# A change to a kernel

A Trainium2 kernel in raw Bass. Each change is traced through the code before it is run; then its result is given, and at the end why.

## The inputs

From the reference program:

~~~python
D_MODEL = 1024
BATCH = 1
SEQ = 512
DEPTH = 2
N_HEADS = 8
HEAD_DIM = 64
ATTN_WIDTH = N_HEADS * HEAD_DIM
CONV_CH = 512
CONV_K = 31
D_FF = 2816
D_PLE = 256
Q_BLOCK = 128
EPS = 1e-6
FFN_RES = 0.5
Q0 = 0
K0 = Q0 + ATTN_WIDTH
V0 = K0 + ATTN_WIDTH
F0 = V0 + ATTN_WIDTH
C0 = F0 + N_HEADS
GA0 = C0 + 2 * CONV_CH
GC0 = GA0 + D_MODEL
IN_COLS = GC0 + D_MODEL
DEPTH_2 = 4
N_MIXERS = 4
N_A = (DEPTH_2 + 3) // 4
N_B = (DEPTH_2 + 2) // 4
N_C = (DEPTH_2 + 1) // 4
N_D = DEPTH_2 // 4
NEG_INF = -1e30
SSM_WIDTH = D_MODEL
SSM_GROUP = 16
SSM_GROUPS = SSM_WIDTH // SSM_GROUP
SSM_STATE = 64
DT_MIN = 1e-3
DT_MAX = 1e-1
SWA_HEADS = D_MODEL // HEAD_DIM
SWA_KV_HEADS = SWA_HEADS // 8
SWA_WIDTH = SWA_HEADS * HEAD_DIM
WINDOW = 128
REL_BUCKETS = 32
REL_MAX_DIST = 128
MLA_HEADS = 16
MLA_NOPE = 64
MLA_ROPE = 32
MLA_V = 64
MLA_KV_RANK = 256
MLA_Q_RANK = 768
MLA_WIDTH = MLA_HEADS * MLA_V
ROPE_BASE = 10000.0
SGU_WIDTH = D_MODEL
SGU_CHUNK = 128
SGU_GROUPS = 16
def setup_inputs(seed=0):
    out = dict(first_inputs(seed))
    for name, value in second_inputs(seed + 1).items():
        if name != "x":
            out[name + "_2"] = value
    return out
def setup_inputs(seed=0):
    import zlib
    import numpy as np
    out = dict(_drawn_inputs(seed))
    spreads = {}
    factors = {}
    for name, (base, spread) in spreads.items():
        noise = np.random.default_rng([zlib.crc32(name.encode()), seed]).standard_normal(out[name].shape)
        drawn = base * np.exp(spread * noise) if base else spread * noise
        out[name] = __import__('jax').numpy.asarray(drawn.astype(out[name].dtype))
    for name, factor in factors.items():
        out[name] = (out[name] * factor).astype(out[name].dtype)
    return out
~~~

## The kernel

This version passes the check below. Parts that the changes do not touch are left out, as marked.

~~~python
import collections
from contextlib import ExitStack, contextmanager
import concourse.bass as bass
import numpy as np
from concourse import mybir
F32 = mybir.dt.float32
F32R = mybir.dt.float32r
BF16 = mybir.dt.bfloat16
I32 = mybir.dt.int32
ALU = mybir.AluOpType
ACT = mybir.ActivationFunctionType
AX = mybir.AxisListType
# ... lines 13 to 18 left out
SEQ = 512
D = 1024
DC = D // P
# ... lines 22 to 24 left out
CONV_CH, CONV_K = 512, 31
CC = CONV_CH // P
FF = 2816
FC = FF // P
PLE = 256
GROUP, GROUPS, STATE = 16, 64, 64
ST = GROUPS * STATE // P
TC = 8
NC = SEQ // TC
# ... lines 34 to 43 left out
        self.sem = handle
# ... lines 45 to 51 left out
        self.sem = handle
        self.n = 0
        self.loop = None
        self.last = None
    def value(self):
        return self.n if self.loop is None else self.loop[0] * self.loop[1] + self.n
    def next(self):
        self.n += 1
        self.last = (self.sem, self.value())
        return self.sem, 1
    def gives(self, sem, value):
        self.last = (sem, value)
# ... lines 64 to 66 left out
        self.last = (self.sem, self.value())
# ... lines 68 to 72 left out
        self.last = (self.sem, self.n)
# ... lines 74 to 82 left out
class Machine:
    def __init__(self, nc, ctx):
        self.nc, self.ctx = nc, ctx
        sem = lambda n: Signal(ctx.enter_context(nc.semaphore(n)))
        self.raw_ready = [ctx.enter_context(nc.semaphore(f"raw_ready{i}")) for i in range(RAW_SLOTS)]
# ... lines 88 to 90 left out
        self.acc_free = [ctx.enter_context(nc.semaphore(f"acc_free{i}")) for i in range(2)]
# ... lines 92 to 95 left out
        self.root = sem("root")
        self.vec = Order(ctx.enter_context(nc.semaphore("vec_order")))
        self.sca = Order(ctx.enter_context(nc.semaphore("sca_order")))
# ... lines 99 to 118 left out
        self.T2 = sb("T2", [P, SEQ])
# ... lines 120 to 123 left out
        self.ps = ctx.enter_context(nc.psum_tensor("ps", [P, 8, SEQ], F32))
    def sb(self, name, shape, dt=F32, ctx=None):
        return (ctx or self.ctx).enter_context(self.nc.sbuf_tensor(name, shape, dt))
class Step:
    def sync(self, e): pass
    def scalar(self, e): pass
    def gpsimd(self, e): pass
    def vector(self, e): pass
    def tensor(self, e): pass
# ... lines 133 to 136 left out
class Gemm(Step):
    needs = ()
    def __init__(self, m, iters, tiles, vec_per_iter=0, rhs_ready=0, splits=0, squares=0, root=None):
        self.m, self.iters, self.body, self.vper = m, iters, tiles, vec_per_iter
        self.rhs_ready, self.root = rhs_ready, root
# ... lines 142 to 158 left out
        self.s0 = m.splits.reserve(iters * splits)
# ... lines 160 to 172 left out
    def sync(self, e):
        m = self.m
        with repeat(e, self.iters) as i:
            j = 0
            for t in self.body:
                for src, k, _ in t.units:
# ... lines 179 to 181 left out
                    parts = src(i) if t.loads > 1 else [src(i)]
# ... lines 183 to 189 left out
    def gpsimd(self, e):
        m = self.m
        with repeat(e, self.iters) as i:
            j = 0
            for t in self.body:
                for src, k, _ in t.units:
# ... lines 196 to 204 left out
        last = self.u0 + self.nu * self.iters
# ... lines 206 to 236 left out
    def tensor(self, e):
        m = self.m
        assert self.root is None or self.iters == 1
        for sem, value in self.needs:
            e.wait_ge(sem, value)
        with repeat(e, self.iters) as i:
            for t, n, j, a in self.walk():
# ... lines 244 to 248 left out
                for x, (src, k, k0) in enumerate(t.units):
# ... lines 250 to 269 left out
    def vector(self, e):
# ... lines 271 to 273 left out
        with repeat(e, self.iters) as i:
            if self.iters > 1:
                m.vec.enter(i, self.vper)
                if self.splits_per:
                    m.vec.last = (m.splits.sem, self.s0 + i * self.splits_per)
                elif self.squares_per:
                    m.vec.last = (m.squares.sem, self.q0 + i * self.squares_per)
            self.si = self.qi = 0
            for t, n, j, a in self.walk():
                b = self.bank(n)
                e.wait_ge(m.unit_done.sem, self.unit(i, j + len(t.units)) + 1)
                self.i, self.freed = i, (m.acc_free[b], self.free(i, n) + 1)
                self.a = self.a0 + a + i * self.na
                ps = m.ps[0:t.cols, b, :]
                if t.act is not None:
                    ga = self.a0 + a
                    e.wait_ge(m.act_out.sem, self.a - 1)
                    pre = m.PRE[0:t.cols, ga % 2, :]
                    ins = t.pre(e, i, pre, ps) if t.pre else e.tensor_tensor(pre, ps, m.R[0:t.cols, :], ALU.mult)
                    ins.then_inc(m.acc_free[b], 1)
# ... lines 294 to 299 stand in the diff
                    t.vec(self, e, i, ps)
                self.vector_tail(e, i, n)
            assert self.si == self.splits_per and self.qi == self.squares_per, (self.si, self.qi)
# ... lines 303 to 308 stand in the diff
        pass
    def vector_tail(self, e, i, n):
        pass
    def gpsimd_tail(self, e, i, j):
        pass
    def scalar_tail(self, e, i, n):
        pass
    def sync_tail(self, e, i, j):
        pass
    def frees(self):
        self.m.vec.last = self.freed
        return self.freed[0], 1
    def split(self, e, high, low, src):
        v = self.m.vec
        e.wait_ge(*v.last)
        e.tensor_copy(high, src).then_inc(*v.next())
        e.wait_ge(*v.last)
        self.si += 1
        e.tensor_tensor(low, src, high.bitcast(F32), ALU.subtract).then_inc(*v.gives(self.m.splits.sem, self.s0 + self.i * self.splits_per + self.si))
    def split_gain(self, e, high, low, src, gain):
        v = self.m.vec
        e.wait_ge(*v.last)
        e.tensor_scalar(high, src, gain, None, ALU.mult).then_inc(*v.next())
        e.wait_ge(*v.last)
        self.si += 1
        e.scalar_tensor_tensor(low, src, gain, high.bitcast(F32), ALU.mult, ALU.subtract).then_inc(*v.gives(self.m.splits.sem, self.s0 + self.i * self.splits_per + self.si))
    def square(self, e, src):
        m, v = self.m, self.m.vec
        e.wait_ge(*v.last)
        e.tensor_tensor(m.SQ[:], src, src, ALU.mult).then_inc(*v.next())
# ... lines 339 to 389 left out
class Thread:
# ... lines 391 to 400 left out
    def go(self, engine, e, n=None):
# ... lines 402 to 404 left out
        if n is None:
            for _ in self.begun[engine]:
                pass
# ... lines 408 to 469 left out
class Flips(Step):
    def __init__(self, m, groups, needs=(), splits=0, squares=0, tiles_out=True):
        self.m, self.groups, self.needs = m, groups, list(needs)
        self.b = m.flips.reserve(len(groups))
        self.s0, self.splits_n = m.splits.reserve(splits), splits
# ... lines 475 to 480 left out
        for sem, value in self.needs:
# ... lines 482 to 500 left out
class VectorStep(Step):
    def __init__(self, m, body, asks=(), splits=0, squares=0, root=None, needs=()):
# ... lines 503 to 505 left out
        self.s0, self.splits_n = m.splits.reserve(splits), splits
        self.root = root
# ... lines 508 to 523 left out
        for sem, value in self.needs:
# ... lines 525 to 533 left out
        self.m.vec.last = (self.m.ask.sem, self.a0 + self.asked)
# ... lines 535 to 540 left out
class Renorm(Step):
    def __init__(self, m, gain, next_gain, y):
        self.m, self.gain, self.next_gain, self.y = m, gain, next_gain, y
        n = 0 if next_gain is None else DC
        self.root = m.next_root or Root(m, D)
# ... lines 546 to 551 left out
        self.s0 = m.splits.reserve(n)
        self.u0 = m.square_used.reserve(DC - 1 if n else 0)
    def squared(self, c):
        m = self.m
        return (m.SQ[:], m.T2[:], m.FUN[:, 0, :], m.FUN[:, 1, :])[c % 4]
# ... lines 557 to 573 left out
    def vector(self, e):
        m, v = self.m, self.m.vec
        self.root.vector(e)
        def low(c):
            e.wait_ge(m.x_high.sem, self.h0 + c + 1)
            e.scalar_tensor_tensor(m.UL[:, c, :], m.X[:, c, :], self.next_gain(c), m.UH[:, c, :].bitcast(F32),
                                   ALU.mult, ALU.subtract).then_inc(*v.gives(m.splits.sem, self.s0 + c + 1))
# ... lines 581 to 601 left out
class Chunked:
    squared = Renorm.squared
    def __init__(self, m, gain):
# ... lines 605 to 607 left out
        self.h0, self.s0 = m.x_high.reserve(n), m.splits.reserve(n)
# ... lines 609 to 617 left out
    def low(self, e, c):
        if self.gain is not None:
# ... lines 620 to 622 left out
            e.scalar_tensor_tensor(m.UL[:, c, :], m.X[:, c, :], self.gain(c), m.UH[:, c, :].bitcast(F32),
                                   ALU.mult, ALU.subtract).then_inc(*v.gives(m.splits.sem, self.s0 + c + 1))
# ... lines 625 to 634 left out
class Attention(Step):
    def __init__(self, m, buf, heads, q, k, v, out, scale, bias=None, mask=None, sink=None,
# ... lines 637 to 645 left out
        self.s0, self.splits_n = m.splits.reserve(splits), splits
# ... lines 647 to 650 left out
        for sem, value in self.needs:
# ... lines 652 to 734 left out
    def scalar(self, e):
        m, B = self.m, self.buf
        for x in range(self.n + 2):
            if x < self.n:
# ... lines 739 to 744 left out
                src = m.ps[:, 2 + x % 2, 0:kk] if self.bias is None else B.S[:, x % 3, 0:kk]
                if self.sink is not None:
                    e.activation(B.ES[:, c:c + 1], self.sink(h), ACT.Exp, bias=B.NM[:, c:c + 1], scale=self.scale)
                e.activation(B.S[:, x % 3, 0:kk], src, ACT.Exp, bias=B.NM[:, c:c + 1], scale=self.scale,
# ... lines 749 to 758 left out
class Heads(Thread):
# ... lines 760 to 791 left out
        for sem, value in self.needs:
# ... lines 793 to 854 left out
    def values(self, e, h, n, x):
        pass
# ... lines 857 to 958 left out
        self.turn, self.to, self.ready = turn, to, ready
# ... lines 960 to 982 left out
class Buf:
    pass
# ... lines 985 to 1015 left out
def build(nc, out, a):
    with ExitStack() as ctx:
        m = Machine(nc, ctx)
        sem = lambda n: Signal(ctx.enter_context(nc.semaphore(n)))
# ... lines 1020 to 1024 left out
        m.decayed, m.gated = sem("decayed"), sem("gated")
# ... lines 1026 to 1034 left out
        param_in = [ctx.enter_context(nc.semaphore(f"param_in{i}")) for i in range(5)]
        x_in = [ctx.enter_context(nc.semaphore(f"x_in{i}")) for i in range(TT)]
        const_in = ctx.enter_context(nc.semaphore("const_in"))
        ple_in = ctx.enter_context(nc.semaphore("ple_in"))
        params_set = ctx.enter_context(nc.semaphore("params_set"))
        stored = ctx.enter_context(nc.semaphore("stored"))
# ... lines 1041 to 1052 left out
        B = Buf()
# ... lines 1054 to 1065 left out
        with ExitStack() as ph:
            G = sb("G", [P, 2 * DC, SEQ], F32, ph)
            Y = sb("Y", [P, CC, SEQ], F32, ph)
            with ExitStack() as sub:
                YP = sb("YP", [P, CC, SEQ], F32, sub)
                QKV = sb("QKV", [P, 3 * CC, SEQ], F32, sub)
                CA = sb("CA", [P, CC, SEQ + CONV_K - 1], F32, sub)
# ... lines 1073 to 1080 left out
        with ExitStack() as ph:
            UF, ZG = sb("UF", [P, DC, SEQ], F32, ph), sb("ZG", [P, DC, SEQ], F32, ph)
            with ExitStack() as sub:
                U2 = sb("U2", [P, ST, 2, NC], F32, sub)
                MT = sb("MT", [P, 2, 2 * 4, P], F32, sub)
                BB, CC_ = sb("BB", [P, 2, ST, GROUP], F32, sub), sb("CC_", [P, 2, ST, GROUP], F32, sub)
                PW = sb("PW", [P, 2, ST, TC + 1], F32, sub)
# ... lines 1088 to 1090 left out
                KONST = sb("KONST", [P, 4 + GROUP], F32, sub)
                BD = sb("BD", [P, 2, 4, 2 * GROUP], F32, sub)
                with ExitStack() as raw:
                    BRAW_, CRAW_ = sb("BRAW", [P, 2, SEQ], F32, raw), sb("CRAW", [P, 2, DC * P], F32, raw)
                PB = sb("PB", [P, 2, 4, TC, GROUP], F32, sub)
                CA_ = sb("CA_", [P, 2, 2, 4, TC + 1, GROUP], F32, sub)
                L1 = sb("L1", [P, 2, 4, P], F32, sub)
                D16 = sb("D16", [P, DC, GROUP], F32, sub)
# ... lines 1099 to 1147 left out
        class Start(Step):
# ... lines 1149 to 1160 left out
            def gpsimd(self, e):
                e.sem_inc(m.low_ready.sem, RAW_SLOTS)
                r = 0
                for s, n in enumerate(n_stage):
                    done = 0
                    while done < n:
# ... lines 1167 to 1170 left out
                        if arg.startswith("conv_w"):
                            src = a["conv_w"][int(arg[-1])].rearrange("j (c p) -> (j c) p", p=P)
                        elif arg == "lam_re" or arg == "lam_im":
                            src = a[f"a_{arg}_2"][0].rearrange("(t g) s -> t (g s)", g=2)
# ... lines 1175 to 1179 left out
                        else:
                            src = a[arg]
                            if len(src.shape) == 1:
                                src = src.rearrange("(r p) -> r p", p=P)
                            else:
                                src = src.rearrange("l (r p) -> (l r) p", p=P)
                        e.dma_start(STAGE[done:done + k, s, :], src[first:first + k, :]).then_inc(param_in[s], 16)
# ... lines 1187 to 1231 left out
        u_ready = m.splits.total
# ... lines 1233 to 1235 left out
        def ffn(l, w_in, w_out, next_gain):
            nonlocal u_ready
            wi, wo = chunks(w_in[l]), chunks(w_out[l])
            def pair_of_tiles(first):
                tiles = []
                for p in range(2):
                    def b_vec(g, e, i, ps, p=p):
# ... lines 1243 to 1246 left out
                        e.tensor_tensor(m.T2[:], m.T[:], m.FUN[:, (g.a0 + p) % 2, :], ALU.mult).then_inc(*v.next())
                        g.split(e, at(HH, i * 2 + (first * 2 + p)), at(HL, i * 2 + (first * 2 + p)), m.T2[:])
                    for half in range(2):
                        src = lambda i, o=half * FF + first * 2 * P + p * P: wi[:, :, bass.ds(i * 2 * P + o, P)]
                        tiles.append(Tile([(src, DC, 0)], U,
# ... lines 1252 to 1254 left out
            g1 = Gemm(m, 1, pair_of_tiles(0), rhs_ready=u_ready, splits=2, root=m.next_root or Root(m, D))
            m.next_root = None
            add(g1)
            add(Gemm(m, FC // 2 - 1, pair_of_tiles(1), vec_per_iter=4, rhs_ready=u_ready, splits=2))
# ... lines 1259 to 1267 left out
            g2 = Gemm(m, DC // 2, tiles, vec_per_iter=4, rhs_ready=g1.s0, splits=2, squares=2)
            add(g2)
            u_ready = g2.s0
        def mixer(l):
            nonlocal u_ready
# ... lines 1273 to 1285 left out
            for c in range(CC):
                def first_half(g, e, i, ps, c=c):
# ... lines 1288 to 1291 left out
                    dst = CA[:, c, CONV_K - 1:]
                    e.tensor_tensor(dst, m.T[:], m.FUN[:, (g.a0 + c) % 2, :], ALU.mult).then_inc(*v.next())
# ... lines 1294 to 1297 left out
            add(Gemm(m, 1, tiles, rhs_ready=u_ready, root=Root(m, D)))
# ... lines 1299 to 1306 left out
            def product(k):
                return (m.T[:], m.T2[:], m.FUN[:, 0, :], m.FUN[:, 1, :])[k % 4]
            class Conv(Thread):
# ... lines 1310 to 1314 left out
                def vector(self, e):
                    for i in range(CC):
                        y = Y[:, i, :]
                        for j in range(DVE_TAPS):
                            src = CA[:, i, j:j + SEQ]
                            wj = gcol(f"conv_w{l}", i + j * CC)
                            e.wait_ge(*v.last)
                            if j == 0:
                                e.tensor_scalar(y, src, wj, gcol("conv_b", i + l * CC), ALU.mult, ALU.add).then_inc(*v.next())
                            else:
                                e.scalar_tensor_tensor(y, src, wj, y, ALU.mult, ALU.add).then_inc(*v.next())
# ... lines 1326 to 1336 left out
                def scalar(self, e):
                    e.wait_ge(m.vec_mark.sem, glu_mark)
                    for i in range(CC):
                        for k in range(SIDE):
# ... lines 1341 to 1343 left out
                            dst = product(k) if k > 0 else YP[:, i, :]
                            e.activation(dst, CA[:, i, j:j + SEQ], ACT.Copy, scale=gcol(f"conv_w{l}", i + j * CC)).then_inc(m.tap_product.sem, 1)
# ... lines 1346 to 1359 left out
            def keep(dst, scale):
                def vec(g, e, i, ps):
                    if scale == 1.0:
                        e.tensor_tensor(dst, ps, m.R[:], ALU.mult).then_inc(*g.frees())
                    else:
                        e.scalar_tensor_tensor(dst, ps, scale, m.R[:], ALU.mult, ALU.mult).then_inc(*g.frees())
# ... lines 1366 to 1369 left out
            add(Woven(m, tiles, [conv_part_of(5)], rhs_ready=u_ready))
# ... lines 1371 to 1430 left out
            add(Woven(m, tiles, [conv_part_of(8), (prep, {"tensor": TT, "vector": 8, "scalar": 8})], rhs_ready=u_ready))
# ... lines 1432 to 1446 left out
            add(Woven(m, [Tile([(lambda i, c=c: w[:, :, GA0 + c * P:GA0 + (c + 1) * P], DC, 0)], U, vec=stay(c)) for c in range(2 * DC)],
                      [conv_part_of(17), (att, {"tensor": n_att, "vector": n_att, "scalar": n_att})], rhs_ready=u_ready))
            gates_done = m.tiles
            gated0 = m.gated.reserve(4)
# ... lines 1451 to 1469 left out
            class ConvOut(Thread):
                def __init__(self, m):
# ... lines 1472 to 1474 left out
                    self.s0 = m.splits.reserve(CC)
# ... lines 1476 to 1499 left out
            def attn_part(c):
                def f(g, e, i, ps):
                    e.wait_ge(m.gated.sem, gated0 + c // 4 + 1)
                    e.tensor_tensor(G[:, c, :], ps, G[:, c, :], ALU.mult).then_inc(*g.frees())
                return f
            def conv_part(c):
                def f(g, e, i, ps):
                    e.wait_ge(m.gated.sem, gated0 + 2 + c // 4 + 1)
                    e.wait_ge(*v.last)
                    e.tensor_tensor(m.T2[:], ps, G[:, DC + c, :], ALU.mult).then_inc(*g.frees())
                    e.wait_ge(*v.last)
                    e.tensor_tensor(m.T2[:], G[:, c, :], m.T2[:], ALU.add).then_inc(*v.next())
                    g.split(e, MH[:, c, :], ML[:, c, :], m.T2[:])
                return f
            class Attended(Woven):
                def scalar_tail(self, e, i, n):
                    if n < 4:
                        if n == 0:
                            m.wait_tiles(e, gates_done)
                        e.activation(G[:, 4 * n:4 * n + 4, :], G[:, 4 * n:4 * n + 4, :], ACT.Sigmoid).then_inc(m.gated.sem, 1)
# ... lines 1520 to 1525 left out
            mg = Gemm(m, 1, [Tile([(lambda i, c=c: wc[:, :, c * P:(c + 1) * P], CC, CC)], U, vec=conv_part(c)) for c in range(DC)],
                      rhs_ready=co.s0 - CC, splits=DC)
            add(mg)
            wo = chunks(a["w_out"][l])
            g2 = Gemm(m, 2, [Tile([(lambda i, c=c: wo[:, :, bass.ds(i * UNIT * P + c * P, P)], DC, 0)], (MH, ML),
                                  vec=lambda g, e, i, ps, c=c: g.residual(e, i * UNIT + c, ps, 1.0, gcol("g_ff2", i * UNIT + c + l * DC)))
                             for c in range(UNIT)], vec_per_iter=8, rhs_ready=mg.s0, splits=UNIT, squares=UNIT)
            add(g2)
            u_ready = g2.s0
        def ple(l):
            nonlocal u_ready
# ... lines 1537 to 1580 left out
            add(Gate(m, 1, [Tile([(lambda i, c=c: wg[:, :, c * P:(c + 1) * P], DC, 0)], U,
                                 act=lambda e, i, pre, fun, c=c: e.activation(G[:, c, :], pre, ACT.Sigmoid))
                            for c in range(DC)], rhs_ready=u_ready, root=Root(m, D)))
# ... lines 1584 to 1611 left out
            add(Proj(m, 1, [Tile([(lambda i, c=c: wp[:, :, c * P:(c + 1) * P], 2, 0)], (PH, PL), vec=proj(c)) for c in range(DC)], rhs_ready=fl.s0))
            add(Close())
            m.next_root = total
            u_ready = st.s0
# ... lines 1616 to 1622 left out
        class Load(Step):
# ... lines 1624 to 1632 left out
            def issue(self, e):
                for sem, value in self.need:
                    e.wait_ge(sem, value)
                for dst, src, sem in self.pairs:
                    e.dma_start(dst, src).then_inc(sem, 16)
        def norm_into_x(gain, next_gain, y=None):
            nonlocal u_ready
            st = Renorm(m, gain, next_gain, y)
            u_ready = st.s0
            add(st)
            m.chunk_root = ChunkRoot(m, st) if next_gain is not None else None
        def scaled(dst):
            def vec(g, e, i, ps):
                e.tensor_tensor(dst(i), ps, m.R[:], ALU.mult).then_inc(*g.frees())
# ... lines 1647 to 1668 left out
        def s5_load():
            BRAW = [BRAW_[:, n, :].rearrange("p (t h) -> p t h", h=GROUP) for n in range(2)]
# ... lines 1671 to 1678 left out
        def s5_params(raw):
# ... lines 1680 to 1682 left out
            S = lambda n: SP_[:, n, :]
            DT, MAG, CO, SI, FR, MAG8, T0, FRE, FIM, A, Bb, Cc_ = [S(n) for n in range(12)]
            i2 = lambda x: x.rearrange("p (t h) -> p t h", h=GROUP)
# ... lines 1686 to 1688 left out
            def ts(e, o, x, s1, s2, op0, op1):
                ins = e.tensor_scalar(o, x, s1, s2, op0, op1) if s2 is not None else e.tensor_scalar(o, x, s1, None, op0)
                ins.then_inc(*v.next())
                e.wait_ge(*v.last)
            def stt(e, o, x, s1, y, op0, op1):
                e.scalar_tensor_tensor(o, x, s1, y, op0, op1).then_inc(*v.next())
# ... lines 1695 to 1708 left out
            class Params(Thread):
# ... lines 1710 to 1747 left out
                def outputs(self, e, g):
                    n, c0 = divmod(g, 2)
                    e.wait_ge(m.flips.sem, self.b + g + 1)
                    bank = m.ps[:, 4 + (self.b + g) % 2, :].rearrange("p (t g h) -> p t g h", g=2, h=GROUP)
                    for x in range(2):
                        r = slice(HD * x, HD * x + HD)
                        dst = CC_[r, n, 16 * c0:16 * c0 + 16, :]
                        ins = e.tensor_copy(dst, bank[r, :, x, :]) if n == 0 else e.tensor_scalar(dst, bank[r, :, x, :], -1.0, None, ALU.mult)
                        ins.then_inc(*v.next()) if x == 0 else ins.then_inc(*v.gives(m.flip_free.sem, self.b + g + 1))
                def vector(self, e):
# ... lines 1758 to 1771 left out
                    for k in range(6):
                        e.tensor_scalar(SEED[:, 0, k, :], FR, float(TC << k), None, ALU.mult).then_inc(*v.next())
# ... lines 1774 to 1806 left out
                    T1, T2_ = i2(m.T[:]), i2(m.T2[:])
# ... lines 1808 to 1822 left out
                    for k in (2, 4):
                        times(e, rab(0, k, 2 * k), rab(1, k, 2 * k), [rab(n, 0, k) for n in range(2)],
                              [seed(n, k // 2).to_broadcast([P, 2, k, ST]) for n in range(2)], half(m.T[:], k), half(m.T2[:], k))
# ... lines 1826 to 1830 left out
                    bc = lambda x: x.unsqueeze(2).to_broadcast([P, ST, GROUP])
                    e.wait_ge(s5_in, raw_in)
                    e.wait_ge(*v.last)
                    times(e, BB[:, 0, :, :], BB[:, 1, :, :], [bc(FRE), bc(FIM)], BRAW, T1, T2_)
                    e.wait_ge(*v.last)
                    yield
                    for g in range(2, 4):
                        self.outputs(e, g)
                        yield
                    e.wait_ge(*v.last)
                    e.memset(BD[:], 0.0).then_inc(*v.next())
                    e.memset(MT[:], 0.0).then_inc(*v.next())
                    e.memset(HS[:, :, :, 0:1], 0.0).then_inc(*v.next())
                    e.memset(DEC[:, :, 0:1], 0.0).then_inc(*v.next())
                    e.tensor_tensor(D16[:], PV[:, col["a_d"]:col["a_d"] + DC].unsqueeze(2).to_broadcast([P, DC, GROUP]),
                                    KONST[:, 4:4 + GROUP].unsqueeze(1).to_broadcast([P, DC, GROUP]), ALU.mult).then_inc(*v.next())
                    e.wait_ge(*v.last)
                    e.sem_inc(m.vec_mark.sem, 1)
            m.s5 = MAG8, times, mark_params
            return Params(m)
        def s5():
# ... lines 1852 to 1859 stand in the diff
                behind = 1
                splits0 = None
                def __init__(self, m):
                    super().__init__(m)
                    self.s0 = m.splits.reserve(DC)
                def sync(self, e):
                    def store_u(c):
                        e.wait_ge(u_staged.sem, c + 1)
                        e.dma_start(u_dram[c], stage(c)).then_inc(u_stored, 16)
                    def load_u(c):
                        e.wait_ge(u_stored, 16 * (c + 1))
                        for r in range(TC):
                            src = u_dram[c].rearrange("(g h) (s c) -> s h g c", h=GROUP, s=TC)[TC - 1 - r]
                            e.dma_start(U2[GROUP * r:GROUP * (r + 1), 4 * c:4 * c + 4, :, :].rearrange("p t g c -> p (t g) c"), src).then_inc(u2_in[c], 16)
                    def store_rows(k):
                        e.wait_ge(rows_out.sem, k + 1)
                        e.dma_start(k_dram[k], KROW[:]).then_inc(rows_stored, 16)
                    def load_mix(k):
                        e.wait_ge(rows_stored, 16 * (k + 1))
                        if k >= 2:
                            e.wait_ge(y_made.sem, k - 1)
                        for r in range(TC):
                            src = k_dram[k].rearrange("(g h) x -> h g x", h=GROUP)[:, :, 0:GROUP * (r + 1)]
# ... lines 1883 to 1898 stand in the diff
                        yield
                        if c in (2, 5):
                            store_rows(c // 3)
                            yield
                        if c in (3, 6):
                            load_mix(c // 3 - 1)
                            yield
                        load_u(c)
                        yield
                    for k in range(1, DC + 1):
                        if 2 <= k < DC:
                            store_rows(k)
                            yield
                            load_mix(k)
                            yield
                        store_y(k - 1)
                        yield
                        load_y(k - 1)
                        yield
                def tensor(self, e):
                    half = lambda g: slice(HD * g, HD * g + HD)
                    for k in range(DC + 1):
                        if k < DC:
# ... lines 1922 to 1933 left out
                            for t in range(4):
                                for n in range(2):
                                    e.matmul(m.ps[32 * t:32 * t + 32, 6, 0:P], BD[:, n, t, :],
                                             CA_[:, k % 2, n, t, 0:TC, :].rearrange("p s h -> p (s h)"), start=(n == 0), stop=False,
                                             skip_group_check=True)
                            e.matmul(m.ps[:, 6, 0:GROUP], m.IDENT[:], D16[:, k, :], start=False, stop=True, skip_group_check=True).then_inc(rows_made.sem, 1)
                            yield
                        if k >= 1:
                            x = k - 1
                            e.wait_ge(states_ready.sem, k)
                            e.wait_ge(mix_in_[x % 2], 16 * TC * (x // 2 + 1))
                            if x > 0:
                                e.wait_ge(y_out.sem, x)
                            out_ = lambda t, g, o: m.ps[half(o), 4 + g, t * NC:(t + 1) * NC]
                            for t in range(4):
                                for g in range(2):
                                    for o in range(2):
                                        e.matmul(out_(t, g, o), MT[:, x % 2, 2 * t + g, half(o)], U2[:, 4 * x + t, g, :], start=True,
# ... lines 1952 to 1960 left out
                        if k < DC:
                            e.wait_ge(inputs_ready.sem, k + 1)
                            e.wait_ge(u2_in[k], 16 * TC)
                            if k > 0:
                                e.wait_ge(states_ready.sem, k)
                            for n in range(2):
                                for t in range(4):
                                    for g in range(2):
                                        ins = e.matmul(m.ps[half(g), 7, (4 * n + t) * NC:(4 * n + t + 1) * NC], L1[:, n, t, half(g)],
                                                       U2[:, 4 * k + t, g, :], start=True, stop=True)
                            ins.then_inc(ends_made.sem, 1)
                            yield
                def scalar(self, e):
                    for k in range(DC + 1):
                        if k < DC:
# ... lines 1976 to 1980 left out
                            for x in range(2):
                                r = slice(HD * x, HD * x + HD)
                                ins = e.activation(BD[r, :, :, GROUP * x:GROUP * x + GROUP], BB[r, :, t0, :], ACT.Copy)
# ... lines 1984 to 1986 left out
                            yield
                            e.wait_ge(rows_flipped.sem, k + 1)
                            if k > 0:
                                e.wait_ge(ends_made.sem, k)
                            for n in range(2):
                                ins = e.activation(L1[:, n, :, :].rearrange("p t x -> p (t x)"), m.ps[:, 2 + n, :], ACT.Copy)
                            ins.then_inc(inputs_ready.sem, 1)
                            yield
                            e.wait_ge(rows_made.sem, k + 1)
                            if k > 0:
                                e.wait_ge(rows_stored, 16 * k)
                            e.activation(KROW[:], m.ps[:, 6, 0:P], ACT.Copy).then_inc(rows_out.sem, 1)
                            yield
                        if 1 <= k < DC:
                            e.wait_ge(states_ready.sem, k)
                            e.activation(DEC[:, :, 1:], MAG8[:, t0].unsqueeze(2).to_broadcast([P, 4, NC - 1]), ACT.Copy).then_inc(decays_made.sem, 1)
                        if k >= 1:
                            e.wait_ge(y_made.sem, k)
                            for g in range(2):
# ... lines 2006 to 2011 stand in the diff
                    e.wait_ge(*v.last)
                    power = lambda lo, n_: [PW[:, n, t0, lo:lo + n_].unsqueeze(3).to_broadcast([P, 4, n_, GROUP]) for n in range(2)]
                    wide = lambda x, n_: [x[:, n, t0, :].unsqueeze(2).to_broadcast([P, 4, n_, GROUP]) for n in range(2)]
                    if k > 0:
                        e.wait_ge(rows_flipped.sem, k)
                    times(e, PB[:, 0], PB[:, 1], power(0, TC), wide(BB, TC), TA, TB)
                    e.wait_ge(*v.last)
                    e.sem_inc(inputs_made.sem, 1)
                    yield
                    if k >= 1:
                        self.turns(e, k - 1)
                        yield
                    if k >= 2:
                        e.wait_ge(y_made.sem, k - 1)
                    e.tensor_copy(CA_[:, k % 2, :, :, 0, :], CC_[:, :, t0, :]).then_inc(*v.next())
                    re, im = CA_[:, k % 2, 0, :, 1:, :], CA_[:, k % 2, 1, :, 1:, :]
                    p, c = power(1, TC), wide(CC_, TC)
                    e.tensor_tensor(re, p[0], c[0], ALU.mult).then_inc(*v.next())
                    e.tensor_tensor(TA, p[1], c[1], ALU.mult).then_inc(*v.next())
# ... lines 2031 to 2041 left out
                def turns(self, e, x):
# ... lines 2043 to 2047 left out
                    square8 = lambda h: (m.T, m.T2)[h][:, 0:4 * NC].rearrange("p (t y b) -> p t y b", y=8, b=8)
                    times(e, turn(0), turn(1), far, near, square8(0), square8(1))
                    e.wait_ge(*v.last)
                def states(self, e, x):
                    two = lambda y: y.rearrange("p (n c) -> p n c", n=2)
                    A, Bq = two(m.T[:]), two(m.T2[:])
# ... lines 2054 to 2087 left out
                            yield from self.tables(e, k)
                        if k == DC:
                            self.turns(e, k - 1)
                        if k >= 1:
                            yield from self.states(e, k - 1)
                        for c in {6: (0, 1, 2, 3), 7: (4,), 8: (5, 6, 7)}.get(k, ()):
                            self.chunk(e, c)
                            yield
                def chunk(self, e, c):
                    e.wait_ge(chan_in[c], 16)
                    times_ = lambda y: y.rearrange("p (c s) -> p c s", s=TC)
                    self.split(e, times_(m.UH[:, c, :]), times_(m.UL[:, c, :]), UF[:, c, :].rearrange("p (s c) -> p c s", s=TC))
            def staged(c):
                def f(g, e, i, ps):
                    if c >= 4:
                        e.wait_ge(u_stored, 16 * (c - 3))
                    by_step = lambda y: y.rearrange("p (c s) -> p s c", s=TC)
                    e.tensor_tensor(stage(c).rearrange("p (s c) -> p s c", s=TC), by_step(ps), by_step(m.R[:]), ALU.mult).then_inc(*g.frees())
                    e.wait_ge(*v.last)
                    e.sem_inc(u_staged.sem, 1)
# ... lines 2108 to 2123 stand in the diff
                    if j == 2:
                        rel_load.issue(e)
                    if j == 6:
                        e.wait_ge(m.flip_free.sem, rel.b + 1)
                        e.dma_start(skew, BROW[:]).then_inc(skewed, 16)
                    if j == 7:
                        e.wait_ge(skewed, 16)
                        e.dma_start(BIAS[:], bass.AP(skew.tensor, 0, [[1, P], [3 * P, SWA_HEADS], [1, 2 * P]])).then_inc(skewed, 16)
                def tensor_tail(self, e, i, n):
                    if n == 2:
                        rel.tensor(e)
                def vector_tail(self, e, i, n):
                    if n == 2:
                        rel.vector(e)
            add(RestOfChunks(cu))
            silu0 = silu_done.reserve(4)
            class Gates(Step):
                def scalar(self, e):
                    m.wait_tiles(e, z_done)
# ... lines 2143 to 2154 stand in the diff
                return f
            rel_load = Load([(RELB[0:32, :], a["rel_bias_2"], swa_in), (RELB[32:33, :], a["c_masked"], swa_in), (HOT[:], a["c_hot"], swa_in), (FLIP[:], a["c_flip"], swa_in),
                             (SINK[:], a["b_sinks_2"][0].partition_broadcast(P), swa_in)])
            def rel_pe(e, bank):
                e.wait_ge(swa_in, 80)
                return e.matmul(bank[0:SWA_HEADS, 0:3 * P], RELB[:], HOT[:], start=True, stop=True)
            def rel_vec(g, e, bank):
                e.wait_ge(*v.last)
                e.tensor_scalar(BROW[:], bank[0:SWA_HEADS, 0:3 * P], 8.0, None, ALU.mult).then_inc(*g.frees())
                e.wait_ge(*v.last)
                e.wait_ge(swa_in, 80)
                e.tensor_scalar(SINK[:], SINK[:], 8.0, None, ALU.mult).then_inc(*v.next())
            rel = Flips(m, [(rel_pe, rel_vec)])
            rel.t0 = 0
            class Turnover(Step):
                b0, o0 = bias_turned.reserve(SWA_HEADS // 2), bias_out.reserve(SWA_HEADS // 2)
                flips = m.flips.total
                def tensor(self, e):
                    e.wait_ge(skewed, 32)
                    e.wait_ge(m.flip_free.sem, self.flips)
# ... lines 2175 to 2184 left out
            gg = Glu(m, 1, [Tile([(lambda i, c=c: wg[:, :, c * P:(c + 1) * P], DC, 0)], U, vec=glu(c),
                                  act=lambda e, i, pre, fun: e.activation(fun, pre, ACT.Sigmoid),
                                  pre=lambda e, i, pre, ps, c=c: e.tensor_scalar(pre, ps, gcol("a_b_glu", c), None, ALU.add)) for c in range(DC)],
                      rhs_ready=cu.s0, splits=DC)
            add(gg)
            out_gemm(chunks(a["a_w_out_2"][0]), UF, (M2H, M2L), gg.s0)
# ... lines 2191 to 2200 left out
        def swa():
# ... lines 2202 to 2204 left out
            plain = lambda first, dst: Tile([(lambda i: w[:, :, first:first + P], DC, 0)], U, vec=scaled(lambda i: dst))
# ... lines 2206 to 2222 left out
            g1 = First(m, 1, [plain(VW0, KB[:, 2, :]), keys(0), keys(1), query(0)], rhs_ready=u_ready, root=m.chunk_root)
# ... lines 2224 to 2240 left out
            g2 = Woven(m, [gate(0)] + [t for c in range(1, DC) for t in (query(c), gate(c))],
                       [(att, {"tensor": pace, "vector": pace, "scalar": pace})], rhs_ready=u_ready)
# ... lines 2243 to 2245 left out
        def mla():
# ... lines 2247 to 2263 left out
            gq = Gemm(m, 1, tiles_of(0, 6, "c_q_norm"), rhs_ready=u_ready, splits=6, squares=6, root=m.chunk_root)
            add(gq)
            gk = Gemm(m, 1, tiles_of(6, 8, "c_kv_norm"), rhs_ready=u_ready, splits=2, squares=2, root=Root(m, Q_RANK, dest=RQ))
            add(gk)
            def rope_k(g, e, i, ps):
# ... lines 2269 to 2272 left out
                e.tensor_tensor(m.T2[top, :], ps[ROPE:2 * ROPE, :], RT[swp, :], ALU.mult).then_inc(*g.frees())
                e.wait_ge(*v.last)
                e.tensor_tensor(m.T[top, :], m.T[top, :], m.T2[top, :], ALU.add).then_inc(*v.next())
# ... lines 2276 to 2280 left out
            add(Gemm(m, 1, [Tile([(lambda i: [w[:, :, ROPE0:Z0], w[:, :, ROPE0 + H2:Z0], w[:, :, ROPE0:ROPE0 + H2]], DC, 0)], U,
                                 cols=2 * ROPE, vec=rope_k, loads=3)], rhs_ready=u_ready, root=Root(m, KV_RANK, dest=RK)))
            add(by_four(w, Z0, DC, act=lambda c: (lambda e, i, pre, fun: e.activation(at(ZC, i * 4 + c), pre, ACT.Silu)),
                        rhs_ready=u_ready))
# ... lines 2285 to 2296 left out
            def query(h):
                def f(g, e, i, ps):
# ... lines 2299 to 2301 left out
                    e.tensor_tensor(m.T2[top, :], ps[swp, :], RT[swp, :], ALU.mult).then_inc(*g.frees())
                    e.wait_ge(*v.last)
                    e.tensor_tensor(QM[top, h % 8, :], m.T[top, :], m.T2[top, :], ALU.add).then_inc(*v.next())
# ... lines 2305 to 2324 left out
            add(Gemm(m, 1, [key_tile(0), query_tile(0), query_tile(1), key_tile(1)], rhs_ready=gq.s0))
# ... lines 2326 to 2330 left out
            add(Woven(m, [t for p in range(1, pairs) for t in pair(p)],
                      [(att, {"tensor": pace, "vector": pace, "scalar": pace})], rhs_ready=gq.s0))
            add(Rest(att))
            out_gemm(chunks(a["c_w_out_2"][0]), YC, U, m.splits.total - DC, needs=[(m.head_out.sem, m.head_out.total)])
        def sgu():
# ... lines 2336 to 2352 left out
            add(by_four(w, D, DC, vec=v_tile, act=lambda c: (lambda e, i, pre, fun: e.activation(at(VF, i * 4 + c), pre, gelu)),
                        vec_per_iter=8, rhs_ready=u_ready, squares=4, root=m.chunk_root))
# ... lines 2355 to 2444 left out
            add(Woven(m, [plain_tile(c) for c in range(DC)] + [gated_tile(c) for c in range(DC)],
                      [(norm, {"tensor": 16, "vector": 16, "scalar": 16}), (turns, {"tensor": 16, "vector": 16})], rhs_ready=u_ready))
# ... lines 2447 to 2465 left out
            s0, t0, c0 = m.y_scaled.reserve(DC), m.y_turned.reserve(DC), m.y_copied.reserve(DC)
            o0, b0, r0 = m.out_made.reserve(2 * TT), m.stat.reserve(1), m.root.reserve(1)
            q0 = m.y_squared.reserve(DC)
            square = lambda c: (m.SQ[:], m.T2[:])[c % 2]
# ... lines 2470 to 2480 left out
            class Last(Gemm):
                def turn(self, e, c):
                    e.wait_ge(m.y_scaled.sem, s0 + c + 1)
# ... lines 2484 to 2498 left out
                def scalar_tail(self, e, i, n):
# ... lines 2500 to 2503 left out
                    e.wait_ge(m.y_scaled.sem, s0 + n + 1)
# ... lines 2505 to 2507 left out
            lg = Last(m, 1, [Tile([(lambda i, c=c: wo[:, :, c * P:(c + 1) * P], DC, 0)], U, vec=last_vec(c)) for c in range(DC)],
                      rhs_ready=mx.s0)
            add(lg)
            class Final(Step):
# ... lines 2512 to 2524 left out
                    e.wait_ge(m.y_copied.sem, c0 + DC)
                    e.wait_ge(*v.last)
                    for t in range(TT):
                        for h in range(2):
                            cols = slice(h * 4 * P, (h + 1) * 4 * P)
                            e.scalar_tensor_tensor(XT[:, t, cols], YT[:, t, cols], B.RI[:, t:t + 1], XT[:, t, cols], ALU.mult, ALU.add).then_inc(m.out_made.sem, 1)
                def sync(self, e):
                    for t in range(TT):
                        for h in range(2):
                            cols = slice(h * 4 * P, (h + 1) * 4 * P)
                            e.wait_ge(m.out_made.sem, o0 + 2 * t + h + 1)
                            e.dma_start(out[0, t * P:(t + 1) * P, cols], XT[:, t, cols]).then_inc(stored, 16)
                    e.wait_ge(stored, 16 * 2 * TT)
            add(Final())
        s5_in, swa_in, mla_in, sgu_in, skewed = [ctx.enter_context(nc.semaphore(n)) for n in ("s5_in", "swa_in", "mla_in", "sgu_in", "skewed")]
        inputs_made, outputs_made, rows_flipped, inputs_ready, rows_made, rows_out, ends_made, states_ready, y_made, y_out, u_staged, silu_done, blocks_made, decays_made = [
            sem(n) for n in ("inputs_made", "outputs_made", "rows_flipped", "inputs_ready", "rows_made", "rows_out", "ends_made",
                             "states_ready", "y_made", "y_out", "u_staged", "silu_done", "blocks_made", "decays_made")]
        u_stored, rows_stored, y_stored = [ctx.enter_context(nc.semaphore(n)) for n in ("u_stored", "rows_stored", "y_stored")]
        mix_in_ = [ctx.enter_context(nc.semaphore(f"mix_in{i}")) for i in range(2)]
        u2_in = [ctx.enter_context(nc.semaphore(f"u2_in{i}")) for i in range(DC)]
        chan_in = [ctx.enter_context(nc.semaphore(f"chan_in{i}")) for i in range(DC)]
        u_dram = nc.dram_tensor("u_dram", [DC, P, SEQ], F32, kind="Internal").ap()
        y_dram = nc.dram_tensor("y_dram", [DC, P, SEQ], F32, kind="Internal").ap()
        k_dram = nc.dram_tensor("k_dram", [DC, P, P], F32, kind="Internal").ap()
        skew = nc.dram_tensor("skew", [SWA_HEADS, 3 * P], F32, kind="Internal").ap()
        bias_turned, bias_out = [Signal(ctx.enter_context(nc.semaphore(n))) for n in ("bias_turned", "bias_out")]
        def second_block():
            norm_into_x(lambda c: gcol("g_final", c), lambda c: gcol("pre_norm", c))
            kinds = [(s5, UF), (swa, YB), (mla, YC), (sgu, YD)]
            for n, (fn, y) in enumerate(kinds):
                fn()
                if n < 3:
                    norm_into_x(lambda c, n=n: gcol("post_norm", n * DC + c), lambda c, n=n: gcol("pre_norm", (n + 1) * DC + c), y)
        first_block()
        second_block()
        finish(m, steps)
def finish(m, steps):
    nc = m.nc
    with nc.Block() as block:
        @block.sync
        def _(e):
            for s in steps:
                s.sync(e)
# ... lines 2569 to 2584 left out
def constants():
# ... lines 2586 to 2592 left out
    parity = (np.arange(P) // GROUP) % 2
    konst = np.zeros((P, 4 + GROUP), np.float32)
    konst[:, 0], konst[:, 1], konst[:, 2] = parity == 0, parity == 1, np.pi / 2
    konst[:, 4:] = np.arange(P)[:, None] % GROUP == np.arange(GROUP)[None]
# ... lines 2597 to 2626 left out
~~~

## The check

Each version is built for the chip and then run in the instruction-level simulator with its race detector on. The run must end, and the outputs must be finite and agree with the reference within bounds. A version can fail by a data race, a semaphore race, a deadlock, NaN or inf, wrong values, a read of memory that it has not written, or a refusal by the build. The simulator fills memory that was never written with NaN and refuses most reads of bytes that still belong to an earlier tile.

## Change 1, to the kernel above

~~~diff
--- before.py
+++ after.py
@@ -294,6 +294,7 @@
                     m.vec.last = self.freed
                     self.fun = m.FUN[0:t.cols, ga % 2, :]
                     if t.vec is not None:
+                        self.vector_ahead(e, i, n)
                         e.wait_ge(m.act_out.sem, self.a + 1)
                         t.vec(self, e, i, None)
                 else:
@@ -303,6 +304,8 @@
             if self.iters > 1:
                 m.vec.leave(self.iters)
         m.wait_tiles(e, self.t0 + self.nt * self.iters)
+    def vector_ahead(self, e, i, n):
+        pass
     def tensor_mid(self, e, i, n):
         pass
     def tensor_tail(self, e, i, n):
@@ -1852,8 +1855,11 @@
             nonlocal u_ready
             w = chunks(a["a_w_in_2"][0])
             MAG8, times, mark_params = m.s5
-            WHOLE_Y = False
-            Y_PARTS = 1 if WHOLE_Y else TC
+            def y_steps(e, x, s0, s1):
+                for s in range(s0, s1):
+                    dst = y_dram[x].rearrange("(g h) (s c) -> s h g c", h=GROUP, s=TC)[s]
+                    src = U2[GROUP * s:GROUP * (s + 1), 4 * x:4 * x + 4, :, :].rearrange("p t g c -> p (t g) c")
+                    e.dma_start(dst, src).then_inc(y_stored, 16)
             stage = lambda c: (m.PRE, m.FUN)[c // 2 % 2][:, c % 2, :]
             TA, TB = [x[:].rearrange("p (t s h) -> p t s h", s=TC, h=GROUP) for x in (m.SQ, m.ROOT)]
             class Chunks(Thread):
@@ -1883,16 +1889,9 @@
                             e.dma_start(MT[GROUP * r:GROUP * (r + 1), k % 2, :, GROUP * (TC - 1 - r):P], src).then_inc(mix_in_[k % 2], 16)
                     def store_y(x):
                         e.wait_ge(y_out.sem, x + 1)
-                        if WHOLE_Y:
-                            e.dma_start(y_dram[x].rearrange("(g h) (s c) -> s h g c", h=GROUP, s=TC),
-                                        U2[:, 4 * x:4 * x + 4, :, :].rearrange("(s h) t g c -> s h (t g) c", h=GROUP)).then_inc(y_stored, 16)
-                            return
-                        for s in range(TC):
-                            dst = y_dram[x].rearrange("(g h) (s c) -> s h g c", h=GROUP, s=TC)[s]
-                            src = U2[GROUP * s:GROUP * (s + 1), 4 * x:4 * x + 4, :, :].rearrange("p t g c -> p (t g) c")
-                            e.dma_start(dst, src).then_inc(y_stored, 16)
+                        y_steps(e, x, 0, TC // 2)
                     def load_y(x):
-                        e.wait_ge(y_stored, 16 * Y_PARTS * (x + 1))
+                        e.wait_ge(y_stored, 16 * TC * (x + 1))
                         e.dma_start(UF[:, x, :], y_dram[x]).then_inc(chan_in[x], 16)
                     for c in range(DC):
                         store_u(c)
@@ -2006,6 +2005,8 @@
                                 ins = e.activation(U2[:, 4 * k - 4:4 * k, g, :], m.ps[:, 4 + g, 0:4 * NC].rearrange("p (t c) -> p t c", c=NC),
                                                    ACT.Gelu_apprx_tanh)
                             ins.then_inc(y_out.sem, 1)
+                            e.wait_ge(y_out.sem, k)
+                            y_steps(e, k - 1, TC // 2, TC)
                             yield
                 def tables(self, e, k):
                     t0 = slice(4 * k, 4 * k + 4)
@@ -2108,16 +2109,18 @@
                 return f
             cu = Chunks(m)
             add(Woven(m, [Tile([(lambda i, c=c: w[:, :, c * P:(c + 1) * P], DC, 0)], U, vec=staged(c)) for c in range(DC)],
-                      [(cu, {'vector': (1, 2, 3, 4, 5, 7, 8, 10), 'tensor': (0, 1, 2, 4, 4, 5, 7, 8), 'scalar': (1, 2, 4, 5, 5, 6, 8, 9), 'sync': (0, 0, 2, 4, 7, 10, 12, 15)})], rhs_ready=u_ready, root=m.chunk_root))
+                      [(cu, {'vector': (1, 2, 3, 4, 5, 7, 8, 10), 'tensor': (0, 1, 2, 4, 4, 5, 7, 8), 'scalar': (1, 2, 4, 5, 5, 6, 8, 9), 'sync': (0, 0, 0, 2, 4, 7, 10, 12)})], rhs_ready=u_ready, root=m.chunk_root))
             add(Woven(m, [Tile([(lambda i, c=c: w[:, :, D + c * P:D + (c + 1) * P], DC, 0)], U,
                                vec=lambda g, e, i, ps, c=c: e.tensor_tensor(ZG[:, c, :], ps, m.R[:], ALU.mult).then_inc(*g.frees()))
                           for c in range(DC)],
-                      [(cu, {'vector': (3, 6, 9, 12, 15, 18, 22, 26), 'tensor': (1, 4, 5, 8, 11, 13, 16, 19), 'scalar': (1, 4, 5, 8, 11, 13, 16, 19), 'sync': (3, 7, 9, 11, 13, 15, 19, 21)})], rhs_ready=u_ready))
+                      [(cu, {'vector': (3, 6, 9, 12, 15, 18, 22, 26), 'tensor': (1, 4, 5, 8, 11, 13, 16, 19), 'scalar': (1, 4, 5, 8, 11, 13, 16, 19), 'sync': (3, 6, 12, 14, 16, 18, 22, 24)})], rhs_ready=u_ready))
             z_done = m.tiles
             class RestOfChunks(Rest):
                 def sync(self, e):
                     pass
             class Glu(Gemm):
+                def vector_ahead(self, e, i, n):
+                    gated(e, n)
                 def sync_tail(self, e, i, j):
                     if j == 0:
                         cu.go("sync", e)
@@ -2143,12 +2146,13 @@
                     for n in range(4):
                         e.activation(ZG[:, 2 * n:2 * n + 2, :], ZG[:, 2 * n:2 * n + 2, :], ACT.Silu).then_inc(silu_done.sem, 1)
             add(Gates())
+            def gated(e, c):
+                e.wait_ge(silu_done.sem, silu0 + c // 2 + 1)
+                e.wait_ge(*v.last)
+                times_ = lambda y: y.rearrange("p (c s) -> p c s", s=TC)
+                e.tensor_tensor(times_(m.T2[:]), UF[:, c, :].rearrange("p (s c) -> p c s", s=TC), times_(ZG[:, c, :]), ALU.mult).then_inc(*v.next())
             def glu(c):
                 def f(g, e, i, ps):
-                    e.wait_ge(silu_done.sem, silu0 + c // 2 + 1)
-                    e.wait_ge(*v.last)
-                    times_ = lambda y: y.rearrange("p (c s) -> p c s", s=TC)
-                    e.tensor_tensor(times_(m.T2[:]), UF[:, c, :].rearrange("p (s c) -> p c s", s=TC), times_(ZG[:, c, :]), ALU.mult).then_inc(*v.next())
                     e.wait_ge(*v.last)
                     e.tensor_tensor(m.T2[:], m.T2[:], g.fun, ALU.mult).then_inc(*v.next())
                     g.split(e, M2H[:, c, :], M2L[:, c, :], m.T2[:])
~~~

### Trace

1. Hunks in order.
 - `Gemm.vector` calls `self.vector_ahead(e, i, n)` before the `act_out` wait. A base method with `pass` is added.
 - `y_steps` is added: DMAs from `U2` to `y_dram[x]`, each adding 16 to `y_stored`. `WHOLE_Y` and `Y_PARTS` go.
 - `store_y` on sync now issues steps 0 to 3. `load_y` waits for `16 * TC * (x + 1)`, the same number as before.
 - `Chunks.scalar` waits on `y_out` and issues steps 4 to 7.
 - The two `sync` schedules of the Woven steps change.
 - `Glu.vector_ahead` calls `gated`; the product `UF * ZG` into `T2` moves there from `glu`.

2. `vector_ahead`. Does the early write of `T2` overtake the previous tile's reader? `gated` waits `silu_done`, then `e.wait_ge(*v.last)`. At that point `m.vec.last = self.freed`, the increment of the `pre` instruction just issued, not the previous split. The `pre` instruction of tile n is a later vector instruction than tile n-1's subtract, which reads `T2`. The old body had the same `v.last` after the same assignment, so `T2` is protected exactly as far as before, except that the `act_out` wait now comes after the write. `act_out` for tile n is raised by an activation that reads `PRE`, so it too followed only the `pre` instruction. Moreover `e.wait_ge(m.act_out.sem, self.a - 1)` concerns earlier activations. What `freed` orders is completion of a vector instruction behind the subtract. The Trainium skill describes the DVE queue as strict FIFO, with a held or drained start after each instruction; the hazard here is write-after-read on one in-order engine with a waited later instruction between. This closes.

3. The product's other operands. `UF[:, c, :]` is written by `load_y`, and `chunk` waits `chan_in[c]` on the vector engine for c = 0 to 7 before Glu, because RestOfChunks finishes that thread. `ZG` is covered by `silu_done`. `f` then begins with a wait on `v.last`, the product's own increment, before `T2 * g.fun`; the `act_out` wait stands between them. `gated` is a name in the enclosing function, bound before `finish` emits any engine code. Gemms other than Glu get `pass`. All closed.

4. Scalar DMA operand. `ins.then_inc(y_out.sem, 1)` sits on the second activation (g = 1). `e.wait_ge(y_out.sem, k)` follows, so both in-order activations have finished before the DMA reads `U2`. The slices `U2[16*s : 16*s+16, 4x:4x+4]` for s = 4 to 7 are partitions 64 to 127, disjoint from sync's 0 to 63. A DMA from ACT is legal. Nothing later rewrites `U2` chunk x in the printed code. Closed for the source.

5. The count on `y_stored`. Each chunk gives 4 x 16 = 64 from sync and 64 from scalar, 128 together. `load_y(x)` waits 128 * (x + 1). For x = 0 that is 128, for x = 4 it is 640, for x = 7 it is 1024. The totals fit. The old form had one issuer, and sync issued nothing for x + 1 before the `load_y(x)` wait, so only the chunk's own eight DMAs could fill the count. Can scalar's half for x + 1 arrive before the wait for x is passed?

6. Dependence of scalar on sync. Scalar's stores for x + 1 follow `y_out`, which follows `e.wait_ge(y_made.sem, k)` with k = x + 2. The tensor work for chunk x + 1 waits `mix_in_[(x+1) % 2]`, so it needs `load_mix(x + 1)`. In sync's second loop, trip k runs `store_rows(k)`, `load_mix(k)`, `store_y(k - 1)`, `load_y(k - 1)`. With k = x + 1, `load_mix(x + 1)` comes before `store_y(x)` and `load_y(x)`. For x = 0, `load_mix(1)` is issued even earlier, at c = 6 in the first loop. So the mix wait does not hold scalar back.

7. Other ties. Scalar's `KROW` copy of trip k waits `rows_stored >= 16 * k`. Before the y work of trip x + 2 this asks for `store_rows(x + 1)`, which also precedes `store_y(x)` on sync. `store_rows(x + 2)`, after `load_y(x)`, is not asked for. The vector and tensor tables wait on `y_made`, `states_ready` and `rows_flipped`, raised by the compute engines; `u2_in` comes from sync's first loop. No printed wait makes scalar's x + 1 stores follow the `load_y(x)` wait. Two ahead is barred: chunk x + 2 needs `load_mix(x + 2)`, after `load_y(x)`.

8. Could the weaving order it through weight tiles? Sync yields: first loop 8 * 2 + 2 + 2 = 20; k = 1 gives 22; k = 2, 3, 4 give 26, 30, 34; `store_rows(5)`, `load_mix(5)` are 35 and 36. The lists sum to 12 + 24 = 36, so `store_y(4)` and `load_y(4)` fall into `Glu.sync_tail` at j = 0. Scalar yields: 3 for k = 0 and 4 per later trip, so `y` of chunk 5 is piece 27, inside the 9 + 19 = 28 of the second Woven. Scalar thus makes chunk 5, with its upper stores, in the step before Glu.

9. Values for x = 4. When sync reaches `load_y(4)`, its landed stores of chunks 0 to 3 give 256. Scalar's of chunks 0 to 5 can give 6 * 64 = 384. The sum is 640, exactly the wait, with none of sync's four DMAs of chunk 4 landed. The load could then read rows of `y_dram[4]` still being written. The page on DMA gives this very hazard: two DMAs in flight on one semaphore let a later one fill the count, and the same queue does not order a load behind the stores.

10. Remaining place, deadlock by the new schedule. `load_y(2)` is piece 30, at tile 5 (12 + 18); scalar's chunk 2 is piece 15, at tile 3 (9 + 8 = 17). `load_mix(3)` is piece 28 at tile 4 (12 + 16), and scalar's chunk 3 is piece 19 there (9 + 11 = 20). `load_mix(5)` at 36 and scalar piece 27 share the last tile. Sync never waits on a later scalar tile in these trips, so no cycle appears. The exact meaning of `go` is left out.

11. Weighing. The vector reordering holds. The fault is `y_stored`, raised from two queues with no printed wait keeping scalar's next chunk behind sync's wait, so different increments can meet `load_y`. The unordered read of `y_dram` is its consequence; the ambiguous wait is met first. Forecast: a semaphore race on `y_stored`, with a reported data race on `y_dram` the next possibility.

Verdict before the run: it fails with a semaphore race (chance of passing: 7 in 100).

### Result

The version failed with a semaphore race.

~~~text
SemaphoreRace: Activation (I-3377) increments semaphore 178:y_stored from 128 to 144 and is not ordered after SP (I-1075)'s wait for it >= 128, which can be met by Activation (I-3351) (incremented it to 16), Activation (I-3352) (incremented it to 32), Activation (I-3353) (incremented it to 48), Activation (I-3354) (incremented it to 64), SP (I-1070) (incremented it to 80), SP (I-1071) (incremented it to 96), SP (I-1072) (incremented it to 112), SP (I-1073) (incremented it to 128) and also by Activation (I-3352) (incremented it to 32), Activation (I-3353) (incremented it to 48), Activation (I-3354) (incremented it to 64), SP (I-1070) (incremented it to 80), SP (I-1071) (incremented it to 96), SP (I-1072) (incremented it to 112), SP (I-1073) (incremented it to 128) and this update: on hardware the wait may pass after either.
~~~

## Trying a fix

Steps 5 to 7 found it. The wait for >= 128 on `y_stored` is SP's `load_y(0)`; I-3351 to I-3354 are Activation's four stores of chunk 0, I-1070 to I-1073 SP's four, and I-3377, taking 128 to 144, is most likely Activation's first store of chunk 1. Each chunk needs its own count.

~~~diff
--- before.py
+++ after.py
@@ -1860,5 +1860,5 @@
                     dst = y_dram[x].rearrange("(g h) (s c) -> s h g c", h=GROUP, s=TC)[s]
                     src = U2[GROUP * s:GROUP * (s + 1), 4 * x:4 * x + 4, :, :].rearrange("p t g c -> p (t g) c")
-                    e.dma_start(dst, src).then_inc(y_stored, 16)
+                    e.dma_start(dst, src).then_inc(y_stored[x], 16)
             stage = lambda c: (m.PRE, m.FUN)[c // 2 % 2][:, c % 2, :]
             TA, TB = [x[:].rearrange("p (t s h) -> p t s h", s=TC, h=GROUP) for x in (m.SQ, m.ROOT)]
@@ -1892,5 +1892,5 @@
                         y_steps(e, x, 0, TC // 2)
                     def load_y(x):
-                        e.wait_ge(y_stored, 16 * TC * (x + 1))
+                        e.wait_ge(y_stored[x], 16 * TC)
                         e.dma_start(UF[:, x, :], y_dram[x]).then_inc(chan_in[x], 16)
                     for c in range(DC):
@@ -2545,5 +2545,6 @@
             sem(n) for n in ("inputs_made", "outputs_made", "rows_flipped", "inputs_ready", "rows_made", "rows_out", "ends_made",
                              "states_ready", "y_made", "y_out", "u_staged", "silu_done", "blocks_made", "decays_made")]
-        u_stored, rows_stored, y_stored = [ctx.enter_context(nc.semaphore(n)) for n in ("u_stored", "rows_stored", "y_stored")]
+        u_stored, rows_stored = [ctx.enter_context(nc.semaphore(n)) for n in ("u_stored", "rows_stored")]
+        y_stored = [ctx.enter_context(nc.semaphore(f"y_stored{i}")) for i in range(DC)]
         mix_in_ = [ctx.enter_context(nc.semaphore(f"mix_in{i}")) for i in range(2)]
         u2_in = [ctx.enter_context(nc.semaphore(f"u2_in{i}")) for i in range(DC)]
~~~

Each of the eight semaphores receives exactly 4 x 16 from SP and 4 x 16 from Activation, so 128 means that all eight stores of that chunk have landed, whatever the next chunk does. The read of `y_dram[x]` is then ordered too. Seven semaphores more put the printed later ones near 205, below 256. A left-out use of `y_stored`, or a deadlock from the new schedules hidden behind the first fault, remains the main risk. Chance of passing: 85 in 100.

The patched version passed the check.

The run confirms that eight increments per chunk on `y_stored[x]` let every wait pass the check; the patched version was not run on a chip. The patch cures the fault. It gives up no overlap or part of the change, and costs seven more semaphores. Activation's stores alone could have had one per chunk, leaving sync's on a shared one, since sync waits in `load_y(x)` before it stores chunk x + 1.

## Why change 1 failed

The rule, which the message carries, is that an increment which a wait for a count does not count races with it when it could help to meet that count in place of one that the wait counted, and is ordered neither after that wait nor after all the increments that the wait counted. Before the change sync alone raised `y_stored`, and it passed the `load_y(x)` wait before it stored chunk x + 1.

A chip could be harmed too (not run): the Trainium skill's page "DMA: Bandwidth & Descriptors" says that two DMAs in flight on one semaphore can let a wait pass early, so `load_y` could read stale rows of `y_dram`.

The trace in hindsight. The forecast was right. Steps 5 to 7 decided it. The run shows the race at x = 0; the 256 + 384 = 640 of step 9 recounts correctly but no run shows it.

Step 8 has one false count, "4 per later trip": trips 1 to 7 yield four times, but trip `DC` yields once. Piece 27 for chunk 5 stands. Step 2 overstates the skill with "a held or drained start after each instruction": the VectorE page says that a next instruction that is not held starts earlier, and that the drain is no data-visibility fence. Step 5's "issued nothing for x + 1" holds only for the stores on `y_stored`, since `store_rows(x + 1)` and `load_mix(x + 1)` come before that wait, as steps 6 and 7 say.

Step 3 rested on `Rest`, left out; steps 8 and 10 rested on the meaning of `go`, left out. The patched version keeps `vector_ahead`, the Activation stores and the schedules, and it passes, so the check finds no fault in them. No data race on `y_dram`, the trace's next possibility, is reported there.

To carry over. When DMA stores that share one completion semaphore are split over two issuing queues, check that each queue's increments for the next round are ordered after the wait on the current round, or after all the increments which that wait counts; otherwise give each round its own semaphore, at least for the queue that can run ahead.
